# A change to a kernel

A Trainium2 kernel in raw Bass. Each change is traced through the code before it is run; then its result is given, and at the end why.

## The inputs

From the reference program:

~~~python
D_MODEL = 1024
BATCH = 1
SEQ = 512
DEPTH = 1
GRID_W = 64
CTX_LEN = 256
EPS = 1e-6
ROPE_BASE = 10000.0
Q_BLOCK = 128
N_MOD = 6
S5_WIDTH = D_MODEL // 4
S5_GROUP = 16
S5_GROUPS = S5_WIDTH // S5_GROUP
S5_STATE = 64
S5_DT_MIN = 0.001
S5_DT_MAX = 0.1
DIFF_HEADS = 4
DIFF_HEAD_DIM = 64
DIFF_V_DIM = 2 * DIFF_HEAD_DIM
DIFF_QK_WIDTH = DIFF_HEADS * 2 * DIFF_HEAD_DIM
DIFF_WIDTH = DIFF_HEADS * DIFF_V_DIM
DIFF_SCALE = DIFF_HEAD_DIM ** -0.5
MLA_HEADS = 4
MLA_Q_RANK = D_MODEL // 4
MLA_KV_RANK = D_MODEL // 8
MLA_NOPE = 64
MLA_ROPE = 32
MLA_V = 64
MLA_WIDTH = MLA_HEADS * MLA_V
MLA_SCALE = (MLA_NOPE + MLA_ROPE) ** -0.5
MIX_WIDTH = S5_WIDTH + DIFF_WIDTH + MLA_WIDTH
IN_SIZES = (S5_WIDTH, DIFF_QK_WIDTH, DIFF_QK_WIDTH, DIFF_WIDTH, MLA_Q_RANK, MLA_KV_RANK, MLA_ROPE)
IN_WIDTH = sum(IN_SIZES)
MOE_GROUPS = 4
MOE_PER_GROUP = 8
MOE_EXPERTS = MOE_GROUPS * MOE_PER_GROUP
MOE_TOP_K = 2
MOE_HIDDEN = D_MODEL // 2
kernel_name = "hybrid_s5_diffattn_mla_hmoe_dit"
~~~

The reference program's inputs, by name, type and shape:

~~~text
x: float32 [1, 512, 1024]
c: float32 [1, 1024]
ctx: float32 [1, 256, 1024]
c_ctx: float32 [1024]
w_mod: float32 [1, 1024, 6144]
b_mod: float32 [1, 6144]
norm_mix_g: float32 [1, 1024]
norm_ffn_g: float32 [1, 1024]
w_in: float32 [1, 1024, 2208]
s5_a_re: float32 [1, 2, 16, 64]
s5_a_im: float32 [1, 2, 16, 64]
s5_log_step: float32 [1, 2, 16]
s5_b_re: float32 [1, 2, 16, 64, 16]
s5_b_im: float32 [1, 2, 16, 64, 16]
s5_c_re: float32 [1, 2, 16, 16, 64]
s5_c_im: float32 [1, 2, 16, 16, 64]
s5_d: float32 [1, 256]
s5_w_glu: float32 [1, 256, 256]
s5_b_glu: float32 [1, 256]
diff_lambda: float32 [1, 4, 64]
diff_subln_g: float32 [1, 128]
mla_q_norm_g: float32 [1, 256]
mla_w_uq: float32 [1, 256, 384]
mla_kv_norm_g: float32 [1, 128]
mla_w_ukv: float32 [1, 128, 512]
w_out: float32 [1, 1024, 1024]
moe_w_group: float32 [1, 1024, 4]
moe_b_group: float32 [1, 4]
moe_w_router: float32 [1, 1024, 32]
moe_b_router: float32 [1, 32]
moe_w1: float32 [1, 32, 1024, 512]
moe_w3: float32 [1, 32, 1024, 512]
moe_w2: float32 [1, 32, 512, 1024]
final_norm_g: float32 [1024]
~~~

## The kernel

This version passes the check below. Parts that the changes do not touch are left out, as marked.

~~~python
import math
from contextlib import ExitStack
import concourse.bass as bass
from concourse import mybir
F32 = mybir.dt.float32
I32 = mybir.dt.int32
ALU = mybir.AluOpType
ACT = mybir.ActivationFunctionType
AX = mybir.AxisListType
P = 128
D = 1024
KD = D // P
# ... lines 13 to 15 left out
NLT = LAT // P
# ... lines 17 to 35 left out
TOPK = 2
NTRI = LAT * TOPK // 65
# ... lines 38 to 49 left out
    ins = [("in", Z_Q - S5W, S5W), ("in", Z_Q, 512), ("in", Z_K, 512), ("in", Z_M, Z_ALL - Z_M), ("in", Z_V, 512)]
    plan = mod(0) + ins + mod(1) + mod(2) + [("out", 0), ("out", 1)]
    return plan, [0, 1, 2, 0, 1, 2, 0, 1, 2] + [0, 1] * 4 + [2, 0]
def build(nc, a, out):
    ctx = ExitStack()
    sems = {}
    def sem(name):
        if name not in sems:
            sems[name] = ctx.enter_context(nc.semaphore(name))
        return sems[name]
# ... lines 60 to 66 left out
        def settle(self):
            self.eng.wait_ge(self.sem, self.n)
    with ctx:
        def sb(name, shape, dt=F32):
            return ctx.enter_context(nc.sbuf_tensor(name, shape, dt))
# ... lines 72 to 74 left out
        HTR = BIG[:, 12288:18432]
        QKV = sb("QKV", [P, 8192])
# ... lines 77 to 79 left out
        CST = sb("CST", [P, 3 * P])
        ident, ones, tri = CST[:, 0:P], CST[:, P:2 * P], CST[:, 2 * P:3 * P]
# ... lines 82 to 89 left out
        GM = sb("GM", [P, D])
# ... lines 91 to 96 left out
        sml = sb("sml", [P, 512])
# ... lines 98 to 106 left out
        epsb = sb("epsb", [P, 1])
# ... lines 108 to 117 left out
        PS = ctx.enter_context(nc.psum_tensor("PS", [P, 4096], F32))
        def bank(b, n=512, off=0):
            return PS[:, 512 * b + off:512 * b + off + n]
# ... lines 121 to 160 left out
        XN = QKV[:, 0:4096].rearrange("p (t d) -> p t d", t=NLT)
        lane1 = QKV[:, 6144:7168].rearrange("p (k t l) -> p k t l", k=TOPK, t=NLT)
        blk1 = QKV[:, 7168:7168 + 3 * NLT * NBLK].rearrange("p (t c b) -> p t c b", t=NLT, c=3)
        blk_of = [blk1[:, :, 0:2, :], S5Z[:, 11520:11520 + 2 * NLT * NBLK].rearrange("p (t c b) -> p t c b", t=NLT, c=2)]
        picked = lane1[:, 0].rearrange("p t l -> p (t l)")[:, 0:TOPK * NLT * NE].rearrange("p (k t e) -> p k t e", k=TOPK, t=NLT)
        GF = QKV[:, 4096:5120]
        fng = QKV[:, 5120:6144]
        ot1 = QKV[:, 6144:7168]
        hfT = HTR[:, 0:4096].rearrange("p (k t) -> p k t", k=KD)
        xhf = S5R[:, 0:4096].rearrange("p (t d) -> p t d", t=NLT)
        hg = MP[:, 6144:7168]
        hgT = QKV[:, 7168:8192].rearrange("p (k s) -> p k s", k=KD)
        ysb = QKV[:, 6144:7168]
        hid = GM[:, 0:512]
        hidT = GM[:, 512:1024].rearrange("p (k s) -> p k s", k=4)
        sg = wglu[:, :, :].rearrange("p k n -> p (k n)")
        rt = S5Z[:, 8192:11520]
        logit = rt[:, 0:144].rearrange("p (t e) -> p t e", t=NLT)
        rev = rt[:, 912:912 + NE]
        mask = rt[:, 144:272].rearrange("p (t e) -> p t e", t=NLT)
        oneh = rt[:, 272:528].rearrange("p (k t e) -> p k t e", k=TOPK, t=NLT)
        emsk = rt[:, 528:656].rearrange("p (t e) -> p t e", t=NLT)
        ra = rt[:, 656:784].rearrange("p (t e) -> p t e", t=NLT)
        rb = rt[:, 784:912].rearrange("p (t e) -> p t e", t=NLT)
        tri_inc, tri128 = rt[:, 1000:1032], rt[:, 1032:1064]
        fb_b, hb_b = rt[:, 1064:1192], rt[:, 1320:1448]
        fqh, endv, tots = rt[:, 2304:2307], rt[:, 2308:2311], rt[:, 2312:2315]
        nbt, left = rt[:, 1196:1200], rt[:, 1448:1449]
        cmpf, cmpq, cmph = rt[:, 1740:1740 + NBLK], rt[:, 2320:2320 + NBLK], rt[:, 1200:1200 + NBLK]
        triI128, rest128 = rt[:, 1504:1536], rt[:, 1536:1568]
        tdb, opp128, qb_b = rt[:, 2384:2512], rt[:, 2512:2544], rt[:, 2544:2672]
        cum = rt[:, 1640:1736].rearrange("p (t e) -> p t e", t=NLT - 1)
        virt, three, less1, kk, not_q, is_h, not_f, in_mix, in_q, quart, vw, vq = (
            rt[:, (1800 if i < 4 else 2424) + 64 * i:(1800 if i < 4 else 2424) + 64 * i + NBLK] for i in range(12))
        n3q, nq, n3f, end_q, n_fq, n_all, cq, cf = (rt[:, 2060 + i:2061 + i] for i in range(8))
        wexp, last2, lanes = rt[:, 1568:1569], rt[:, 1570:1571], rt[:, 3200:3328]
        goh = rt[:, 1260:1276].rearrange("p (t g) -> p t g", t=NLT)
        gra = rt[:, 1276:1292].rearrange("p (t g) -> p t g", t=NLT)
        gidxf = rt[:, 1292:1308].rearrange("p (t g) -> p t g", t=NLT)
        junk = S5R[:, 8960:9984]
        junk2 = HTR[:, 4096:5120]
        rp = MP[:, 5648:6672].rearrange("p (i n) -> p i n", i=4)
# ... lines 203 to 208 stand in the diff
        u_d = dram("u_d", [2 * P, CH, NCH])
        k_d = dram("k_d", [P, 2, KW])
        y_d = dram("y_d", [2 * P, CH, NCL])
        xh_d = dram("xh_d", [LAT, D])
        pair_d = dram("pair_d", [TOPK * LAT + 1, D])
        perm_d = dram("perm_d", [2, D])
        plan, slot_of = stream_plan()
        NL = len(plan)
        at = {what: n for n, what in enumerate(plan)}
        KH = KD // 2
        wbuf = [x.rearrange("p (m n) -> p m n", m=3) for x in (BIG[:, 0:12288], BIG[:, 12288:24576], S5Z[:, 0:12288])]
        def w13(side):
            return wbuf[side][:, 0:2].rearrange("p m (k h) -> p m k h", k=KD)
        def w2s(side):
            return wbuf[side][:, 2].rearrange("p (k d) -> p k d", k=4)
        def wslot(n, width=512):
            return W[:, slot_of[n], 0:KD * width].rearrange("p (k n) -> p k n", k=KD)
        def mslot(n):
            return W[:, slot_of[n], :].rearrange("p (k n) -> p k n", k=2)
        def before_in_slot(n):
            same = [m for m in range(n) if slot_of[m] == slot_of[n]]
            return same[-1] if same else None
        U_ORDER = (0, 2, 1, 3)
        ztiles = [("u", h) for h in U_ORDER]
        ztiles += [("q", t) for t in range(NCT, NT)] + [("k", t) for t in range(NT)] + [("m", t) for t in range(NT)]
        ztiles += [("v", t) for t in range(5)] + [("uq", 2), ("uq", 3), ("uq", 4), ("g", 0), ("g", 1), ("v", 5), ("uq", 5)]
        ztiles += [("kn", i) for i in range(4)] + [("nv", i) for i in range(3)]
        zi = {w: n for n, w in enumerate(ztiles)}
        turns = [w for w in ztiles if w[0] in ("q", "k", "m")] + [("uq", 2), ("uq", 3), ("kr", 0), ("uq", 4), ("uq", 5)]
        ti = {w: n for n, w in enumerate(turns)}
        blocks = [("d", h, t) for h in range(DH) for t in range(NLT)] + [("l", h, t) for h in range(MH) for t in range(NLT)]
        units = [(b, m) for b, w in enumerate(blocks) for m in range(2 if w[0] == "d" else 1)]
        unit0 = {b: min(u for u, (bb, _) in enumerate(units) if bb == b) for b in range(len(blocks))}
        NHD = DH + MH
        first_u = lambda b: unit0[b]
        last_u = lambda b: unit0[b] + (1 if blocks[b][0] == "d" else 0)
        ND = 2 * DH * NLT
        def unit_row(u):
            at0 = 1024 * (u % 3) if u < ND else 1024 * (u % 2)
            return PS[:, at0:at0 + TOK]
# ... lines 249 to 270 left out
        def _(sp):
            sp.dma_start(rows[R_C:R_C + 8], a["c"][0].rearrange("(r e) -> r e", e=P)).then_inc(sem("c_in"), 16)
            sp.dma_start(rows[R_CC:R_CC + 8], a["c_ctx"].rearrange("(r e) -> r e", e=P)).then_inc(sem("c_in"), 16)
            def load_tokens(t):
                src = a["ctx"][0, t * P:(t + 1) * P, :] if t < NCT else a["x"][0, (t - NCT) * P:(t - NCT + 1) * P, :]
                sp.dma_start(xs[:, t, :], src).then_inc(sem(f"tile_in{t}"), 16)
# ... lines 277 to 294 left out
            for t in range(NLT):
                sp.dma_start(XN[:, t, :], a["x"][0, t * P:(t + 1) * P, :]).then_inc(sem("xr_in"), 16)
            sp.dma_start(GF, a["b_mod"][0][F_G * D:(F_G + 1) * D].partition_broadcast(P)).then_inc(sem("gf_in"), 16)
            sp.wait_ge(sem("b7"), b7_n[("o", DH - 1)] + 1)
            sp.dma_start(fng, a["final_norm_g"].partition_broadcast(P)).then_inc(sem("fng_in"), 16)
# ... lines 300 to 361 left out
            for t in range(NLT):
                for k in range(TOPK):
                    sp.dma_start(yk_of[t][:, k, :], pair_d[k * LAT + t * P:k * LAT + (t + 1) * P, :]).then_inc(
                        sem(f"tile_in{t}"), 16)
            for t in range(NLT):
                sp.wait_ge(sem("fin"), t + 1)
                sp.dma_start(out[0, t * P:(t + 1) * P, :], XN[:, t, :]).then_inc(sem("out_done"), 16)
            sp.wait_ge(sem("out_done"), 16 * NLT)
        @block.gpsimd
        def _(pool):
            st = Chain(pool, "pool_steps")
            st(pool.memset(CST[:, 0:P], 0.0))
            st(pool.memset(ones, 1.0))
            st(pool.memset(epsb[:, :], EPS))
            st(pool.memset(held[:, :], 0.0))
            st.settle()
            pool.affine_select(out=ident, in_=ident, compare_op=ALU.not_equal, fill=1.0, base=0,
                               pattern=[[-1, P]], channel_multiplier=1).then_inc(sem("ident"), 1)
            st(pool.affine_select(out=tri, in_=ones, compare_op=ALU.is_gt, fill=0.0, base=0,
# ... lines 381 to 384 left out
            for half in range(2):
                r = slice(GRID_W * half, GRID_W * half + GRID_W)
# ... lines 387 to 399 left out
            pool.memset(epsb[:, :], EPS).then_inc(sem("consts"), 1)
# ... lines 401 to 412 left out
            small(GM[:, :], a["b_mod"][0][M_G * D:(M_G + 1) * D].partition_broadcast(P), "gm_in")
# ... lines 414 to 479 left out
            def scatter(b):
# ... lines 481 to 485 left out
                pool.indirect_dma_start(pair_d, bass.IndirectOffsetOnAxis(sidx[:, 0:1], 0), ysb, None,
                                        bounds_check=TOPK * LAT, oob_is_err=False).then_inc(sem("y_sc"), 16)
# ... lines 488 to 503 left out
        def _(pe):
            mm, tr = pe.matmul, pe.transpose
            pe.wait_ge(sem("ident"), 1)
            pe.wait_ge(sem("c_in"), 32)
            tr(bank(1, R_BMOD), rows[0:R_BMOD, :], ident[0:R_BMOD, 0:R_BMOD]).then_inc(sem("c_t"), 1)
            def ring_wait(n):
                pe.wait_ge(sem(f"ring_in{slot_of[n]}"), 16 * sum(slot_of[m] == slot_of[n] for m in range(n + 1)))
            def mod_rows(g, r, b):
                n = at[("mod", g, r)]
                ring_wait(n)
                for kk in range(2):
                    k = 2 * r + kk
                    for j in range(4):
                        ins = mm(PS[32 * j:32 * j + 32, 512 * b:512 * b + 512], silu_c[:, k, :],
                                 mslot(n)[:, kk, 512 * j:512 * j + 512], start=(k == 0), stop=(k == KD - 1))
                ins.then_inc(sem("mod_used"), 1)
            def turn_mod(g, b):
                pe.wait_ge(sem("modrow"), g + 1)
                for j in range(4):
                    ins = tr(bank(b, P, j * P), modrow_of[g][:, j * P:(j + 1) * P], ident)
                ins.then_inc(sem("modt"), 1)
            def turn_tokens(t):
# ... lines 526 to 529 left out
                for k in range(KD):
                    ins = tr(bank(2 * (t % 3) + k // 4, P, (k % 4) * P), xs[:, t, k * P:(k + 1) * P], ident)
# ... lines 532 to 535 left out
            tr(bank(0, NROW), rows[0:NROW, :], ident[0:NROW, 0:NROW]).then_inc(sem("cols_t"), 1)
            pe.wait_ge(sem("lsb"), 1)
            tr(bank(7, 16), lsb[:, :, :].rearrange("p g s -> p (g s)"), ident[0:16, 0:16]).then_inc(sem("ls_t"), 1)
# ... lines 539 to 553 left out
            for i in range(8):
                ins = tr(bank(6 + i // 4, P, (i % 4) * P), cn[:, i, :], ident)
# ... lines 556 to 567 left out
            def turn_tile(w):
# ... lines 569 to 574 left out
                if w[0] in ("q", "k"):
                    for h in range(DH):
                        ins = tr(bank(b, P, h * P), src[:, h * P:(h + 1) * P], ident)
                elif w[0] == "m":
                    lat = w[1] >= NCT
                    for j in range(0 if lat else 2, 3):
                        ins = tr(bank(b, P, j * P), src[:, j * P:(j + 1) * P], ident)
                else:
                    for h in range(MH):
                        ins = tr(PS[0:MQ, 512 * b + h * P:512 * b + (h + 1) * P], src[:, h * MQ:(h + 1) * MQ], ident)
                ins.then_inc(sem("turned"), 1)
            def turn_rope():
# ... lines 587 to 589 left out
                for t in range(NT):
                    ins = tr(PS[0:MR, 2048 + t * P:2048 + (t + 1) * P], KR[:, t, :], ident)
# ... lines 592 to 605 left out
            def project(kind, t):
                w = (kind, t)
                dst = z_bank(w)
                tok = slice(t * P, (t + 1) * P)
# ... lines 610 to 617 left out
                else:
                    pe.wait_ge(sem("turned_out"), ti[("m", t)] + 1)
                    lt = slice((t - NCT) * P, (t - NCT + 1) * P)
# ... lines 621 to 623 left out
            def s5_kernel(d):
# ... lines 625 to 630 left out
                for c in range(2):
                    for r in range(2):
                        for j in range(4):
                            q = 4 * c + j
                            ins = mm(PS[32 * j:32 * j + 32, 512 * 6 + c * P:512 * 6 + (c + 1) * P], BBar[:, r, q, :],
# ... lines 636 to 638 left out
            def s5_turn(d):
                pe.wait_ge(sem("pb"), d + 1)
                for c in range(4):
# ... lines 642 to 645 left out
                    for j in range(4):
                        r, q = divmod(4 * c + j, NPAIR)
                        ins = tr(bank(6 + c % 2, P, j * P), PB[:, r, q].rearrange("p i n -> p (i n)"), ident)
                    ins.then_inc(sem("pb_t"), 1)
            def s5_inputs(d, r):
                pe.wait_ge(sem("pbt"), 4 * (d + 1))
                pe.wait_ge(sem("u_in"), 16 * CH)
                for hq in range(2):
# ... lines 654 to 656 left out
                    for j in range(4):
                        q = 4 * hq + j
                        for g2 in range(2):
                            at0 = 512 * (6 + hq) + j * NCH
                            ins = mm(PS[NS * g2:NS * g2 + NS, at0:at0 + NCH],
                                     PBT[:, r, q, NS * g2:NS * g2 + NS], UU[:, 2 * q + g2, :], start=True, stop=True)
                    ins.then_inc(sem("bu"), 1)
            def s5_outputs(d):
# ... lines 665 to 674 left out
                for r in range(2):
                    for q in range(NPAIR):
                        for g2 in range(2):
                            s = slice(NS * g2, NS * g2 + NS)
# ... lines 679 to 772 left out
            def scores(u):
# ... lines 774 to 777 left out
                if kind == "d":
                    s, kt, qt = slice(DHD * m, DHD * m + DHD), KT, QT
                else:
                    s, kt, qt = slice(0, MQ), MKT, MQT
# ... lines 782 to 785 left out
            def turn_probs(b, dst, ks):
                for i, k in enumerate(ks):
                    kind, h, t = blocks[b]
                    src = pbuf[:, 2 * (b % 2) + (1 if kind == "d" else 0), :]
                    ins = tr(PS[:, dst + i * P:dst + (i + 1) * P], src[:, k * P:(k + 1) * P], ident)
# ... lines 791 to 814 left out
            def pair_values(hd, c):
                for k in range(NT):
                    for j in range(2):
                        v0 = MV * (hd - DH - 1 + j)
                        ins = mm(PS[MV * j:MV * j + MV, 3072:3584][:, c], MVV[:, k, v0:v0 + MV], pT[:, j, k, c],
                                 start=(k == 0), stop=(k == NT - 1))
                return ins
            def squares(h):
                bank7(("ss", h))
                pe.wait_ge(sem("sq"), h + 1)
                for t in range(NLT):
                    ins = mm(bank(7, 1, t), sq[:, t * P:(t + 1) * P], ones[:, 0:1], start=True, stop=True)
                ins.then_inc(sem("b7"), 1)
            def roots(h):
                bank7(("root", h))
                pe.wait_ge(sem("diag"), h + 1)
                mm(bank(7), ones, sq, start=True, stop=True).then_inc(sem("b7"), 1)
            def wide(term, half):
                bank7(("wide", term, half))
                q = 32 * (2 * (term % 2) + half)
                mm(bank(7), ones[q:q + 1, :], modrow_of[term // 2][q:q + 1, :], start=True, stop=True).then_inc(sem("b7"), 1)
# ... lines 836 to 858 left out
            for b in range(NBD, len(blocks)):
# ... lines 860 to 867 left out
                if b == 4 * (DH + 2):
                    pe.wait_ge(sem("pt_out"), turned_n(b - 1))
                    pair_values(DH + 1, slice(0, LAT)).then_inc(sem("o_l"), 1)
                if b == len(blocks) - 3:
                    pe.wait_ge(sem("b6_free"), 1)
                if b >= len(blocks) - 3:
                    t = b - len(blocks) + 3
                    pe.wait_ge(sem("pt_out"), turned_n(b - 1))
                    pair_values(NHD - 1, slice(t * P, (t + 1) * P))
                if b == len(blocks) - 1:
                    pe.wait_ge(sem("probs"), len(units) - 1)
                    ring_wait(at[("out", 0)])
                    out_part(0, range(KD - 1))
                turn_whole(b)
            wide(F_G, 0)
            out_part(1, range(KD - 1))
            wide(F_G, 1)
            pe.wait_ge(sem("pt_out"), turned_n(len(blocks) - 1))
            pair_values(NHD - 1, slice(3 * P, 4 * P)).then_inc(sem("o_l"), 1)
            out_part(2, range(KD - 1))
            pe.wait_ge(sem("b6_free"), 2)
            def turn_normed(t):
                pe.wait_ge(sem("xhf"), t + 1)
                if t >= 2:
                    pe.wait_ge(sem("hfT_a"), t - 1)
                    pe.wait_ge(sem("hfT_d"), t - 1)
                for k in range(KD):
                    ins = tr(bank(4 + 2 * (t % 2) + k // 4, P, (k % 4) * P), xhf[:, t, k * P:(k + 1) * P], ident)
                ins.then_inc(sem("xhf_tr"), 1)
            for i in range(3):
                out_part(i, (KD - 1,))
            for i in range(3, 2 * NLT):
                if i >= 4:
                    pe.wait_ge(sem("xn"), i - 3)
                if i == NLT:
                    ring_wait(at[("out", 1)])
                out_part(i, range(KD))
                if i > NLT:
                    turn_normed(i - NLT - 1)
            pe.wait_ge(sem("xn"), 5)
            for t in range(NLT):
                if t == NLT // 2:
                    turn_normed(NLT - 1)
                pe.wait_ge(sem("hfT_a"), t + 1)
                pe.wait_ge(sem("hfT_d"), t + 1)
                for k in range(KD):
# ... lines 914 to 922 stand in the diff
                ins = mm(PS[0:NE, 2560:2561], mask[:, t, :], ones[:, 0:1], start=(t == 0), stop=(t == NLT - 1))
            ins.then_inc(sem("cnt"), 1)
            mm(bank(6, P), tri, mask.rearrange("p t e -> p (t e)"), start=True, stop=False)
            warm(1)
            pe.wait_ge(sem("cum"), 1)
            mm(bank(6, 96, 32), ones, cum.rearrange("p t e -> p (t e)"), start=False, stop=False)
            mm(bank(4, P), ones, tri, start=True, stop=True)
            warm(1)
            pe.wait_ge(sem("nb"), 1)
            ends = PS[0:NE, 2568:2571]
            mm(PS[:, 2564:2567], ones[0:NE, :], fqh[0:NE, :], start=True, stop=True)
            mm(ends, tri_inc[0:NE, :], fqh[0:NE, :], start=True, stop=False)
            mm(ends[:, 1:2], ones[0:NE, 0:NE], fqh[0:NE, 0:1], start=False, stop=False)
            mm(ends[:, 2:3], ones[0:NE, 0:NE], fqh[0:NE, 0:1], start=False, stop=False)
            mm(ends[:, 2:3], ones[0:NE, 0:NE], fqh[0:NE, 1:2], start=False, stop=True).then_inc(sem("ends"), 1)
            mm(bank(6, P).rearrange("p (t e) -> p t e", t=NLT), fb_b[0:NE, :], tri128[0:NE, :].unsqueeze(1).to_broadcast([NE, NLT, NE]),
               start=False, stop=True)
            mm(bank(6, NE, 128), fb_b[0:NE, :], triI128[0:NE, :], start=True, stop=True)
            mm(bank(6, NE, 160), fb_b[0:NE, :], rest128[0:NE, :], start=True, stop=False)
            mm(bank(6, NE, 160), qb_b[0:NE, :], tri128[0:NE, :], start=False, stop=True)
            mm(bank(6, NE, 192), qb_b[0:NE, :], opp128[0:NE, :], start=True, stop=False)
            mm(bank(6, NE, 192), hb_b[0:NE, :], tri128[0:NE, :], start=False, stop=True)
            mm(bank(6, NE, 224), hb_b[0:NE, :], ident[0:NE, 0:NE], start=True, stop=True).then_inc(sem("place"), 1)
            warm(8)
            for k in range(TOPK):
                pe.wait_ge(sem("spread"), k + 1)
                for t in range(NLT):
                    ins = mm(bank(5, 2 * NBLK), lane1[:, k, t, :], blk_of[k][:, t].rearrange("p c b -> p (c b)"),
                             start=(k == 0 and t == 0), stop=(k == TOPK - 1 and t == NLT - 1))
                ins.then_inc(sem("filled"), 1)
            pe.wait_ge(sem("cmp"), 1)
            mm(PS[0:1, 3584:3584 + NBLK], ones[0:NE, 0:1], cmph[0:NE, :], start=True, stop=False)
            mm(PS[0:1, 3584:3584 + NBLK], wexp[0:NE, :], cmpq[0:NE, :], start=False, stop=False)
            mm(PS[0:1, 3584:3584 + NBLK], wexp[0:NE, :], cmpf[0:NE, :], start=False, stop=True).then_inc(sem("bt"), 1)
            warm(3)
            pe.wait_ge(sem("routed"), 1)
# ... lines 959 to 961 left out
            def turn_rows(b):
# ... lines 963 to 966 left out
                for k in range(KD):
                    ins = tr(bank(k // 4, P, (k % 4) * P), hg.rearrange("p (q k) -> p k q", k=KD)[:, k, :], ident)
                ins.then_inc(sem("hg_tr"), 1)
            def up(b, size, side, nth):
# ... lines 971 to 974 left out
                for piece in range(2):
                    pe.wait_ge(sem(f"w13_in{piece}{side}"), 32 * nth)
                    for k in range(KH * piece, KH * (piece + 1)):
                        if size == "quarter":
                            few = hgT[:, k, 64:128].rearrange("p (x b) -> p x b", b=2)[:, :, 0]
                            for n in range(4):
                                w, m = divmod(n, 2)
                                ins = mm(PS[32 * n:32 * n + 32, 1024:1280], few,
                                         w13(side)[:, w, k, 256 * m:256 * m + 256], start=(k == 0), stop=(k == KD - 1))
                            continue
                        for m in range(2):
                            if size == "half":
                                r = slice(64 * m, 64 * m + 64)
                                ins = mm(PS[r, 1024:1536].rearrange("p (m h) -> p m h", m=2), hgT[:, k, 64:128],
# ... lines 989 to 992 left out
            def turn_hid(b, size):
                pe.wait_ge(sem("hid"), b + 1)
                for k in range(4 if size == "full" else 2):
                    m, f = divmod(k, 2)
                    ins = tr(bank(4, P, k * P), hid[:, 256 * m:256 * m + 256].rearrange("p (q f) -> p f q", f=2)[:, f, :], ident)
                ins.then_inc(sem("hid_t"), 1)
            def down(b, size, side, nth):
                pe.wait_ge(sem("hidT"), b + 1)
                pe.wait_ge(sem(f"w2_in{side}"), 16 * nth)
                if not isinstance(b, int) or b >= 1:
                    pe.wait_ge(sem("ysb"), 2 * b)
                if size != "full":
                    for k in range(4):
                        for n in range(2):
                            ins = mm(PS[64 * n:64 * n + 64, 2560:3072], hidT[:, k % 2, 64 * (k // 2):64 * (k // 2) + 64],
                                     w2s(side)[:, k, 512 * n:512 * (n + 1)], start=(k == 0), stop=(k == 3))
                else:
                    for n in range(2):
                        for k in range(4):
                            ins = mm(bank(5 + n), hidT[:, k, :], w2s(side)[:, k, 512 * n:512 * (n + 1)], start=(k == 0), stop=(k == 3))
                ins.then_inc(sem("w2_used"), 1)
            def step(i, j, size, size_before):
                b, side = 3 * i - 2 + j, (1 + j) % 3
                up(b, size, side, i + 1 if j == 2 else i)
                turn_rows(b + 1)
                down(b - 1, size_before, j, i)
                turn_hid(b, size)
            warm(3)
            turn_rows(0)
            warm(2)
            up(0, "half", 0, 1)
            turn_rows(1)
            turn_hid(0, "half")
            with pe.Fori(1, mixed + 1) as i:
                step(i, 0, "half", "half")
                step(i, 1, "full", "half")
                step(i, 2, "quarter", "full")
            with pe.Fori(mixed + 1, small + 1) as i:
                for j in range(3):
                    step(i, j, "quarter", "quarter")
            with pe.Fori(small + 1, last + 1) as i:
# ... lines 1034 to 1039 stand in the diff
            def small(dst, src, name):
                act.dma_start(dst, src).then_inc(sem(name), 16)
            def vec(ap, n):
                return ap.rearrange("(r e) -> r e", e=P)[0:n]
            small(rows[R_BMOD:R_BMOD + 48], vec(a["b_mod"][0], 48), "rows_in")
            act.wait_ge(sem("c_cols"), 1)
            A(silu_t[:, :], cols[:, 0:16], ACT.Sigmoid).then_inc(sem("sig_c"), 1)
            small(rows[R_GMIX:R_GMIX + 8], vec(a["norm_mix_g"][0], 8), "rows_in")
            small(rows[R_GFFN:R_GFFN + 8], vec(a["norm_ffn_g"][0], 8), "rows_in")
            small(rows[R_SD:R_SD + 2], vec(a["s5_d"][0], 2), "rows_in")
            small(rows[R_BGLU:R_BGLU + 2], vec(a["s5_b_glu"][0], 2), "rows_in")
            small(rows[R_QN:R_QN + 2], vec(a["mla_q_norm_g"][0], 2), "rows_in")
            small(rows[R_KVN:R_KVN + 1], vec(a["mla_kv_norm_g"][0], 1), "rows_in")
            small(rows[R_SUB:R_SUB + 1], vec(a["diff_subln_g"][0], 1), "rows_in")
            small(rows[R_ARE:R_ARE + 16], a["s5_a_re"][0].rearrange("d (q g) p -> (d q) (g p)", g=2), "rows_in")
            small(rows[R_AIM:R_AIM + 16], a["s5_a_im"][0].rearrange("d (q g) p -> (d q) (g p)", g=2), "rows_in")
            act.wait_ge(sem("consts"), 1)
            ajk = Chain(act, "act_steps")
            def root_ms(src, n, dst, what, jnk):
                ajk(A(jnk, src, ACT.Square, accum_out=dst))
                ajk.settle()
                A(dst, dst, ACT.Sqrt, scale=1.0 / n, bias=epsb[:, 0:1]).then_inc(sem(what), 1)
            def mod_copy(g, b):
                act.wait_ge(sem("mod_used"), KD // 2 * (g + 1))
                A(modrow_of[g], bank(b), ACT.Copy).then_inc(sem("modrow"), 1)
            def squares_of(t):
                act.wait_ge(sem(f"tile_in{t}"), 16)
                root_ms(xs[:, t, :], D, sml[:, t:t + 1], "x_ms", junk)
            act.wait_ge(sem("turns"), 1)
            A(turn[:, 2], turn[:, 0], ACT.Sin, scale=TWO_PI_DOWN).then_inc(sem("rope_t"), 1)
            A(turn[:, 1], turn[:, 1], ACT.Sin, scale=TWO_PI_DOWN).then_inc(sem("rope_t"), 1)
            act.wait_ge(sem("ls_t"), 1)
            A(s5p[:, 0, :], bank(7, 16), ACT.Exp).then_inc(sem("step"), 1)
            act.wait_ge(sem("lam_s"), 1)
            A(sml[:, 490:492], sml[:, 490:492], ACT.Exp).then_inc(sem("lam_e"), 1)
            act.wait_ge(sem("ars"), 1)
# ... lines 1076 to 1095 left out
            def turn_out(w):
# ... lines 1097 to 1101 left out
                lt = slice((t - NCT) * P, (t - NCT + 1) * P)
                tok = slice(t * P, (t + 1) * P)
# ... lines 1104 to 1109 left out
                elif kind == "kr":
                    act.wait_ge(sem("y_out"), 16 * CH)
                    for h in range(MH):
                        ins = A(MKT[MN:MQ, h, :], PS[0:MR, 2048:2048 + TOK], ACT.Copy)
# ... lines 1114 to 1131 left out
            def squares_of_m(t):
# ... lines 1133 to 1139 left out
                if t >= NCT:
                    A(sml[:, 16 + t:17 + t], sml[:, 16 + t:17 + t], ACT.Sqrt, scale=1.0 / QRANK, bias=epsb[:, 0:1])
                A(sml[:, 24 + t:25 + t], sml[:, 24 + t:25 + t], ACT.Sqrt, scale=1.0 / KVRANK, bias=epsb[:, 0:1]).then_inc(
# ... lines 1143 to 1192 left out
            def probs_out(b, src0, ks, n):
# ... lines 1194 to 1201 left out
                A(pT[:, hd % 2, ks.start:ks.stop, t * P:(t + 1) * P],
                  PS[:, src0:src0 + len(ks) * P].rearrange("p (k q) -> p k q", k=len(ks)), ACT.Copy).then_inc(sem("pt_out"), 1)
# ... lines 1204 to 1238 left out
            for t in range(NLT):
                act.wait_ge(sem("xn"), NLT + t + 1)
                root_ms(XN[:, t, :], D, sml[:, 32 + t:33 + t], "xn_ms", junk2)
# ... lines 1242 to 1251 left out
            A(wts[:, 4, :], wts[:, 4, :], ACT.Exp).then_inc(sem("e_exp"), 1)
# ... lines 1253 to 1264 left out
                    ins = A(hgT[:, k, :], bank(0, P, k * P), ACT.Identity, scale=fcp[:, 0, k:k + 1], bias=fcp[:, 1, k:k + 1])
                ins.then_inc(sem("hgT_a"), 1)
            def silu(b, size):
                act.wait_ge(sem("w13_used"), 2 * b + 2)
                if not isinstance(b, int) or b >= 1:
                    act.wait_ge(sem("hid"), b)
                if size == "quarter":
                    A(sg[64:128, 0:256], PS[0:64, 1024:1280], ACT.Silu).then_inc(sem("sg"), 1)
                else:
                    n = 256 if size == "half" else 512
                    A(sg[:, 0:n], bank(2, n), ACT.Silu).then_inc(sem("sg"), 1)
            def hidden_T(b, size):
                act.wait_ge(sem("hid_t"), b + 1)
                if not isinstance(b, int) or b >= 1:
                    act.wait_ge(sem("w2_used"), b)
                if size == "quarter":
                    for f in range(2):
                        ins = A(hidT[:, f, :].rearrange("p (x b) -> p x b", b=2)[:, :, 0], bank(4, 64, P * f + 64), ACT.Copy)
                    ins.then_inc(sem("hidT"), 1)
                else:
                    n = 2 if size == "half" else 4
                    A(hidT[:, 0:n, :].rearrange("p k s -> p (k s)"), bank(4, n * P), ACT.Copy).then_inc(sem("hidT"), 1)
            def step(b, size):
                silu(b, size)
                rows_T(b + 1)
                hidden_T(b, size)
            act.wait_ge(sem("slots"), 2)
            rows_T(0)
            step(0, "half")
            with act.Fori(1, mixed + 1) as i:
                for j, size in enumerate(("half", "full", "quarter")):
                    step(3 * i - 2 + j, size)
            with act.Fori(mixed + 1, small + 1) as i:
                for j in range(3):
                    step(3 * i - 2 + j, "quarter")
            with act.Fori(small + 1, last + 1) as i:
# ... lines 1301 to 1308 stand in the diff
            st = Chain(dve, "dve_steps")
            tt, ts, stt, cp = V.tensor_tensor, V.tensor_scalar, V.scalar_tensor_tensor, V.tensor_copy
            def bc(ap, n, axis):
                x = ap.unsqueeze(axis)
                shape = list(x.shape)
                shape[axis] = n
                return x.to_broadcast(shape)
            def fraction(x, tmp):
                st(ts(tmp, x, MAGIC, MAGIC, ALU.add, ALU.subtract))
                st.settle()
                st(tt(x, x, tmp, ALU.subtract))
                st.settle()
            st(V.memset(silu_c[:, :, :], 0.0))
            st.settle()
            dve.wait_ge(sem("c_t"), 1)
            cp(cols[:, 0:R_BMOD], bank(1, R_BMOD)).then_inc(sem("c_cols"), 1)
            dve.wait_ge(sem("c_cols"), 1)
            dve.wait_ge(sem("sig_c"), 1)
            tt(silu_c[:, :, 0:2], silu_t[:, :].rearrange("p (v k) -> p k v", v=2),
               cols[:, 0:16].rearrange("p (v k) -> p k v", v=2), ALU.mult).then_inc(sem("silu_c"), 1)
            dve.wait_ge(sem("consts"), 1)
            st(cp(pos_f[:, :, :], pos_i[:, :, :]))
            st(cp(mul_f[:, :, :], mul_i[:, :, :]))
            st(cp(io_f[:, :], io_i))
            st(cp(tok_f[:, :], tok_i))
            st(V.memset(none[:, :], float(SLOT_NONE)))
            st.settle()
            st(V.memset(none[0:1, 0:1], 0.0))
            st(V.memset(none[0:1, 1:2], float(TOPK * LAT + 1)))
            st.settle()
            for axis in range(2):
                for f0, nf, o in ((0, 16, 16 * axis), (16, 8, 32 + 8 * axis)):
                    st(tt(turn[:, 0, :, o:o + nf], bc(pos_f[:, axis, :], nf, 2), bc(freq[:, f0:f0 + nf], NLT, 1), ALU.mult))
            st.settle()
            fraction(turn[:, 0], turn[:, 1])
            st(ts(turn[:, 1], turn[:, 0], 0.25, None, ALU.add))
            st.settle()
            fraction(turn[:, 1], turn[:, 2])
            cp(sml[:, 501:502], epsb[:, :]).then_inc(sem("turns"), 1)
# ... lines 1348 to 1392 left out
            for v in range(2):
                st(stt(gmc[:, :, v], modc[:, 8 * M_SC:8 * M_SC + 8, v], 1.0, cols[:, R_GMIX:R_GMIX + 8],
                       ALU.add, ALU.mult))
            st.settle()
            cp(sml[:, 500:501], epsb[:, :]).then_inc(sem("gmc"), 1)
# ... lines 1398 to 1405 left out
            ctv = PS[:, 3072:4096].rearrange("p (i q g n) -> p i q g n", i=8, q=4, g=2)
            for g2 in range(2):
                s = slice(NS * g2, NS * g2 + NS)
# ... lines 1409 to 1422 left out
            def s5_setup(d, between=lambda i: None):
# ... lines 1424 to 1435 left out
                cp(sml[:, 502:503], epsb[:, :]).then_inc(sem("ang"), 1)
# ... lines 1437 to 1471 left out
                for g2 in range(2):
                    s = slice(NS * g2, NS * g2 + NS)
                    for r in range(2):
                        st(cp(BBar[s, r, :, GRP * g2:GRP * (g2 + 1)], bb[r][s]))
                def times_powers(dst, x0, k0, nk, negate):
# ... lines 1477 to 1488 left out
                    if negate:
                        st(stt(dst[1].rearrange("p q k n -> p (q k n)"), a0.rearrange("p q k n -> p (q k n)"), -1.0,
# ... lines 1491 to 1499 left out
                cp(sml[:, 504:505], epsb[:, :]).then_inc(sem("cl"), 1)
                between(2)
                times_powers([PB[:, 0], PB[:, 1]], bb, k0, CH, False)
                cp(sml[:, 503:504], epsb[:, :]).then_inc(sem("pb"), 1)
# ... lines 1504 to 1508 left out
            def s5_scan(d):
# ... lines 1510 to 1547 left out
                cp(sml[:, 505:506], epsb[:, :]).then_inc(sem("hh"), 1)
# ... lines 1549 to 1572 left out
            def evacuate(w):
# ... lines 1574 to 1617 left out
                if n is not None:
                    cp(sml[:, 506:507], epsb[:, :]).then_inc(sem("qr"), 1)
                cp(sml[:, 507:508], epsb[:, :]).then_inc(sem("z_free"), 1)
# ... lines 1621 to 1644 left out
            for h in range(2):
                st(stt(YT[:, h], UT[:, h, :, NCC:], cols[:, R_SD + h:R_SD + h + 1], YT[:, h], ALU.mult, ALU.add))
# ... lines 1647 to 1660 left out
            cp(sml[:, 511:512], epsb[:, :]).then_inc(sem("qr"), 1)
# ... lines 1662 to 1664 left out
            for mo in range(2):
# ... lines 1666 to 1668 left out
                cp(sml[:, 509 + mo:510 + mo], epsb[:, :]).then_inc(sem("z_free"), 1)
# ... lines 1670 to 1677 left out
            stt(gfc[:, :], modc[:, 8 * F_SC:8 * F_SC + 8, 0], 1.0, cols[:, R_GFFN:R_GFFN + 8], ALU.add,
# ... lines 1679 to 1682 left out
            def combine(b):
# ... lines 1684 to 1698 left out
                stt(p1, p1, sml[:, 209 + u:210 + u], p0, ALU.mult, ALU.add).then_inc(sem("pc"), 1)
            def diagonal(h):
                dve.wait_ge(sem("b7"), b7_n[("root", h - 1) if h >= 1 else ("ss", DH - 1)] + 1)
                tt(sq.rearrange("p (t n) -> p t n", t=NLT), bc(ident, NLT, 1), bc(ssq[:, NLT * h:NLT * h + NLT], P, 2),
                   ALU.mult).then_inc(sem("diag"), 1)
            def sums_of_squares(h):
# ... lines 1705 to 1713 left out
                cp(sml[:, 508:509], epsb[:, :]).then_inc(sem("ssq"), 1)
            def add_wide(term, half):
                dve.wait_ge(sem("b7"), b7_n[("wide", term, half)] + 1)
                dve.wait_ge(sem("gm_in" if term == M_G else "gf_in"), 16)
                g = (GM if term == M_G else GF)[:, 512 * half:512 * half + 512]
# ... lines 1719 to 1722 left out
            for b in range(len(blocks)):
# ... lines 1724 to 1739 left out
                if b in root_at:
                    h = root_at[b]
                    dve.wait_ge(sem("b7"), b7_n[("root", h)] + 1)
                    stt(mix[:, 2 + h, :], mix[:, 2 + h, :], sml[:, 494:495], bank(7), ALU.mult, ALU.mult).then_inc(
# ... lines 1744 to 1750 left out
            def add_mixer(i):
                half, t = divmod(i, NLT)
                c = slice(512 * half, 512 * half + 512)
                dve.wait_ge(sem("op"), i + 1)
                tmp = ot1[:, 512 * (i % 2):512 * (i % 2) + 512]
                st(tt(tmp, bank(i % 4), GM[:, c], ALU.mult))
                st.settle()
                tt(XN[:, t, c], XN[:, t, c], tmp, ALU.add).then_inc(sem("xn"), 1)
# ... lines 1759 to 1761 left out
            for t in range(NLT):
# ... lines 1763 to 1766 left out
                ts(xhf[:, t, :], XN[:, t, :], sml[:, 36 + t:37 + t], None, ALU.mult).then_inc(sem("xhf"), 1)
# ... lines 1768 to 1774 left out
            st(ts(tri_inc[0:NE, :], ident[0:NE, 0:NE], 1.0, None, ALU.mult))
# ... lines 1776 to 1778 left out
            st(ts(wexp[0:NE], ident[0:NE, NE - 1:NE], -float(NE), 1.0, ALU.mult, ALU.add))
# ... lines 1780 to 1788 left out
            st(stt(vw, three, -3.0, io_f[:, :], ALU.mult, ALU.add))
# ... lines 1790 to 1795 left out
            st(tt(last2[0:NE], ident[0:NE, NE - 2:NE - 1], ident[0:NE, NE - 1:NE], ALU.add))
# ... lines 1797 to 1803 left out
            def first_max(dst, x, n, top, tmp):
# ... lines 1805 to 1810 left out
                st(V.tensor_reduce(wts[:, 7, :], tmp, AX.X, ALU.max))
                st.settle()
                st(tt(dst, bc(rev[:, 0:n], NLT, 1), bc(wts[:, 7, :], n, 2), ALU.is_equal))
                st.settle()
            gl, el = logit[:, :, 0:NGR], logit[:, :, NGR:]
            first_max(goh, gl, NGR, wts[:, 2, :], gra)
            tt(gra, gl, bc(wts[:, 2, :], NGR, 2), ALU.subtract).then_inc(sem("g_in"), 1)
# ... lines 1818 to 1823 left out
            first_max(oneh[:, 0], emsk, NE, wts[:, 5, :], ra)
            st(stt(emsk, oneh[:, 0], -2e30, emsk, ALU.mult, ALU.add))
            st.settle()
            first_max(oneh[:, 1], emsk, NE, wts[:, 6, :], ra)
            tt(mask, oneh[:, 0], oneh[:, 1], ALU.add).then_inc(sem("mask"), 1)
            tt(wts[:, 4, :], wts[:, 6, :], wts[:, 5, :], ALU.subtract).then_inc(sem("e_in"), 1)
# ... lines 1830 to 1835 left out
            cnt = PS[0:NE, 2560:2561]
# ... lines 1837 to 1841 left out
            st(tt(fqh[0:NE, 0:1], left[0:NE], ident[0:NE, 0:1], ALU.max))
            st.settle()
            st(stt(left[0:NE], fqh[0:NE, 0:1], -float(P), cnt, ALU.mult, ALU.add))
            st(cp(fb_b[0:NE, :], fqh[0:NE, 0:1].to_broadcast([NE, P])))
            st.settle()
            st(stt(fqh[0:NE, 2:3], left[0:NE], 32.0, last2[0:NE], ALU.is_gt, ALU.max))
            st.settle()
            st(stt(fqh[0:NE, 1:2], left[0:NE], 0.0, fqh[0:NE, 2:3], ALU.is_gt, ALU.is_gt))
# ... lines 1850 to 1853 left out
            st(cp(tots, PS[:, 2564:2567]))
            st(cp(endv[0:NE], PS[0:NE, 2568:2571]))
# ... lines 1856 to 1863 left out
            st(stt(vw, not_f, tf, kk, ALU.mult, ALU.add))
# ... lines 1865 to 1877 left out
            st(stt(cq, n3q, 1.0, nq, ALU.add, ALU.subtract))
            st(stt(vw, is_h, nq, vw, ALU.mult, ALU.add))
# ... lines 1880 to 1882 left out
            st(stt(vq, in_q, cq, less1, ALU.mult, ALU.add))
            st(tt(cf, tf, cq, ALU.add))
            st.settle()
            st(stt(virt, vw, cf, vq, ALU.subtract, ALU.add))
            st.settle()
            st(stt(vw, virt, n_fq, quart, ALU.is_ge, ALU.mult))
            st.settle()
            st(stt(virt, vw, 256.0, virt, ALU.mult, ALU.add))
# ... lines 1891 to 1907 left out
            pos, blk = rb[:, 0:TOPK, 0:NLT], rb[:, TOPK:2 * TOPK, 0:NLT]
            st(tt(picked, oneh, bc(emsk, TOPK, 1), ALU.mult))
# ... lines 1910 to 1916 left out
            st(stt(pos, blk, -float(P), pos, ALU.mult, ALU.add))
            st.settle()
            dve.wait_ge(sem("e_exp"), 3)
            for k in range(TOPK):
# ... lines 1921 to 1928 left out
                cp(sml[:, 508 + k:509 + k], epsb[:, :]).then_inc(sem("spread"), 1)
# ... lines 1930 to 1933 left out
            dve.wait_ge(sem("filled"), TOPK)
# ... lines 1935 to 1938 left out
            lower, upper = slice(0, 64), slice(64, 128)
            st(stt(slots[lower, :, 0], empty[upper], none[upper, 0:1], got[upper, 0, :], ALU.mult, ALU.add))
            stt(slots[upper, :, 0], empty[lower], none[lower, 0:1], got[lower, 0, :], ALU.mult, ALU.add).then_inc(sem("slots"), 1)
            st(stt(row, empty, none[:, 1:2], got[:, 1, :], ALU.mult, ALU.add))
            st.settle()
            stt(slots[:, :, 1], row, -1.0, got[:, 0, :], ALU.add, ALU.add).then_inc(sem("slots"), 1)
            dve.wait_ge(sem("g_exp"), 1)
            dve.wait_ge(sem("e_exp"), 1)
            st(V.tensor_reduce(wts[:, 3, :], gra, AX.X, ALU.add))
            st(ts(wts[:, 2, :], wts[:, 4, :], 1.0, None, ALU.add))
            st.settle()
            st(tt(wts[:, 3, :], wts[:, 3, :], wts[:, 2, :], ALU.mult))
            st.settle()
            st(V.reciprocal(wts[:, 0, :], wts[:, 3, :]))
            st.settle()
            st(tt(wts[:, 1, :], wts[:, 4, :], wts[:, 0, :], ALU.mult))
            st(stt(left[0:1], tf[0:1], -2.0, n_all[0:1], ALU.mult, ALU.add))
            st(stt(n3q[0:1], n3q[0:1], 1.0 / 3.0, tf[0:1], ALU.mult, ALU.add))
# ... lines 1957 to 1971 left out
            ts(btab[:, 0:NBLK], PS[0:1, 3584:3584 + NBLK], float(NE - 1), None, ALU.min).then_inc(sem("routed"), 1)
# ... lines 1973 to 1983 left out
            def hidden(b, size):
                dve.wait_ge(sem("sg"), b + 1)
                if size == "quarter":
                    tt(hid[64:128, 0:256], sg[64:128, 0:256], PS[64:128, 1024:1280], ALU.mult).then_inc(sem("hid"), 1)
                elif size == "half":
                    tt(hid[:, 0:256], sg[:, 0:256], bank(2, 256, 256), ALU.mult).then_inc(sem("hid"), 1)
                else:
                    tt(hid, sg, bank(3), ALU.mult).then_inc(sem("hid"), 1)
            def results(b, size):
                dve.wait_ge(sem("w2_used"), b + 1)
                if not isinstance(b, int) or b >= 1:
                    dve.wait_ge(sem("y_sc"), 16 * b)
                for n in range(2):
                    c = slice(512 * n, 512 * n + 512)
                    if size != "full":
                        r = slice(64 * n, 64 * n + 64)
                        tt(ysb[0:64, c], PS[r, 2560:3072], GF[r, c], ALU.mult).then_inc(sem("ysb"), 1)
                    else:
                        tt(ysb[0:64, c], PS[64:128, 2560 + 512 * n:3072 + 512 * n], GF[64:128, c], ALU.mult)
                        tt(ysb[64:128, c], PS[0:64, 2560 + 512 * n:3072 + 512 * n], GF[0:64, c], ALU.mult).then_inc(sem("ysb"), 1)
            def step(b, size, size_before):
                hidden(b, size)
                rows_T(b + 1)
                results(b - 1, size_before)
            rows_T(0)
            hidden(0, "half")
            rows_T(1)
            with dve.Fori(1, mixed + 1) as i:
                step(3 * i - 2, "half", "half")
                step(3 * i - 1, "full", "half")
                step(3 * i, "quarter", "full")
            with dve.Fori(mixed + 1, small + 1) as i:
                for j in range(3):
                    step(3 * i - 2 + j, "quarter", "quarter")
            with dve.Fori(small + 1, last + 1) as i:
                for j in range(3):
                    step(3 * i - 2 + j, "half", "half")
            results(3 * last, "half")
            def last_root(t):
                dve.wait_ge(sem("f_ms"), t + 1)
# ... lines 2024 to 2042 stand in the diff
        "moe_b_group", "moe_w_router", "moe_b_router", "moe_w1", "moe_w3", "moe_w2", "final_norm_g"]
def kernel(**inputs):
    import numpy as _np
    import concourse.bacc as _bacc
    from concourse import mybir as _mybir
    from concourse.bass_utils import run_bass_kernel_spmd as _run
    nc = _bacc.Bacc("TRN2", target_bir_lowering=False, num_devices=1)
    arrays, args = {}, {}
    for name in _INS:
        v = _np.ascontiguousarray(inputs[name])
        arrays[f"in_{name}"] = v
        args[name] = nc.dram_tensor(f"in_{name}", v.shape, _mybir.dt.from_np(v.dtype), kind="ExternalInput").ap()
    out = nc.dram_tensor("out", (1, LAT, D), F32, kind="ExternalOutput").ap()
    build(nc, args, out)
    r = _run(nc, [arrays], core_ids=[0])
    return r.results[0]["out"]
~~~

## The check

Each version is built for the chip and then run in the instruction-level simulator with its race detector on. The run must end, and the outputs must be finite and agree with the reference within bounds. A version can fail by a data race, a semaphore race, a deadlock, NaN or inf, wrong values, a read of memory that it has not written, or a refusal by the build. The simulator fills memory that was never written with NaN and refuses most reads of bytes that still belong to an earlier tile.

## Change 1, to the kernel above

~~~diff
--- before.py
+++ after.py
@@ -203,6 +203,8 @@
         jk = MP[:, 6672:6928]
         wts = sb("wts", [P, 8, NLT])
         fcp = sb("fcp", [P, 2, KD])
+        diag = GM[:, 0:512].rearrange("p (t k c) -> p t k c", t=NLT // 2, k=TOPK)
+        sum_of = {0: PS[:, 3072:4096], 2: PS[:, 1024:2048]}
         yk_of = [buf[:, 2048 * i:2048 * i + 2048].rearrange("p (k d) -> p k d", k=TOPK) for buf in (MP, HTR) for i in range(2)]
         def dram(name, shape, dt=F32):
             return nc.dram_tensor(name, shape, dt).ap()
@@ -914,9 +916,9 @@
                     ins = mm(bank(0, NGR + NE, t * (NGR + NE)), hfT[:, k, t * P:(t + 1) * P], wrt[:, k, :],
                              start=(k == 0), stop=(k == KD - 1))
             ins.then_inc(sem("logits"), 1)
-            def warm(n):
+            def warm(n, b=3):
                 for _ in range(n):
-                    mm(bank(3, 3 * P), ones, CST[:, 0:3 * P], start=True, stop=True)
+                    mm(bank(b, 3 * P), ones, CST[:, 0:3 * P], start=True, stop=True)
             warm(5)
             pe.wait_ge(sem("mask"), 1)
             for t in range(NLT):
@@ -1034,6 +1036,19 @@
                 for j in range(3):
                     step(i, j, "half", "half")
             down(3 * last, "half", 0, last + 1)
+            warm(12, 7)
+            pe.wait_ge(sem("diag"), 1)
+            for t in sum_of:
+                for n in range(2):
+                    c = slice(512 * n, 512 * n + 512)
+                    mm(sum_of[t][:, c], ident, XN[:, t, c], start=True, stop=False)
+            for t in sum_of:
+                pe.wait_ge(sem(f"tile_in{t}"), 16 + 16 * TOPK)
+                for k in range(TOPK):
+                    for n in range(2):
+                        c = slice(512 * n, 512 * n + 512)
+                        ins = mm(sum_of[t][:, c], diag[:, t // 2, k, :], yk_of[t][:, k, c], start=False, stop=(k == TOPK - 1))
+                ins.then_inc(sem("summed"), 1)
         @block.scalar
         def _(act):
             A = nc.scalar.activation
@@ -1301,8 +1316,8 @@
                 for j in range(3):
                     step(3 * i - 2 + j, "half")
             for t in range(NLT):
-                act.wait_ge(sem("x_out"), t + 1)
-                root_ms(XN[:, t, :], D, sml[:, 40 + t:41 + t], "f_ms", junk2)
+                act.wait_ge(sem("summed" if t in sum_of else "x_out"), t // 2 + 1)
+                root_ms(sum_of[t] if t in sum_of else XN[:, t, :], D, sml[:, 40 + t:41 + t], "f_ms", junk2)
         @block.vector
         def _(dve):
             V = nc.vector
@@ -2024,19 +2039,30 @@
                 V.reciprocal(sml[:, 44 + t:45 + t], sml[:, 40 + t:41 + t]).then_inc(sem("f_root"), 1)
             def finish(t):
                 dve.wait_ge(sem("f_root"), t + 1)
-                stt(XN[:, t, :], XN[:, t, :], sml[:, 44 + t:45 + t], fng, ALU.mult, ALU.mult).then_inc(sem("fin"), 1)
-            dve.wait_ge(sem("fng_in"), 16)
-            for t in range(NLT):
+                stt(XN[:, t, :], sum_of[t] if t in sum_of else XN[:, t, :], sml[:, 44 + t:45 + t], fng, ALU.mult, ALU.mult).then_inc(
+                    sem("fin"), 1)
+            def add_pairs(t):
                 dve.wait_ge(sem(f"tile_in{t}"), 16 + 16 * TOPK)
                 y0, y1 = yk_of[t][:, 0, :], yk_of[t][:, 1, :]
                 st(stt(XN[:, t, :], y0, wts[:, 0, t:t + 1], XN[:, t, :], ALU.mult, ALU.add))
                 st.settle()
                 stt(XN[:, t, :], y1, wts[:, 1, t:t + 1], XN[:, t, :], ALU.mult, ALU.add).then_inc(sem("x_out"), 1)
-                if t >= 1:
-                    last_root(t - 1)
-                    finish(t - 1)
-            last_root(NLT - 1)
-            finish(NLT - 1)
+            for t in sum_of:
+                for k in range(TOPK):
+                    st(ts(diag[:, t // 2, k, :], ident, wts[:, k, t:t + 1], None, ALU.mult))
+            st.settle()
+            cp(sml[:, 510:511], epsb[:, :]).then_inc(sem("diag"), 1)
+            dve.wait_ge(sem("fng_in"), 16)
+            add_pairs(1)
+            last_root(0)
+            finish(0)
+            last_root(1)
+            finish(1)
+            add_pairs(3)
+            last_root(2)
+            finish(2)
+            last_root(3)
+            finish(3)
 _INS = ["x", "c", "ctx", "c_ctx", "w_mod", "b_mod", "norm_mix_g", "norm_ffn_g", "w_in", "s5_a_re", "s5_a_im",
         "s5_log_step", "s5_b_re", "s5_b_im", "s5_c_re", "s5_c_im", "s5_d", "s5_w_glu", "s5_b_glu", "diff_lambda",
         "diff_subln_g", "mla_q_norm_g", "mla_w_uq", "mla_kv_norm_g", "mla_w_ukv", "w_out", "moe_w_group",
~~~

### Trace

1. The diff, in order.
   - Names: `diag = GM[:, 0:512]` viewed as [t/2, k, c] (2 x 2 x 128 = 512 columns). `sum_of[0]` is PS 3072:4096 (banks 6, 7) and `sum_of[2]` is PS 1024:2048 (banks 2, 3).
   - PE: `warm(n, b=3)` gains a bank argument.
   - PE tail: `warm(12, 7)`, a wait on `diag` at 1, four identity matmuls from XN, waits on `tile_in0` and `tile_in2` at 48, eight matmuls from `diag` and `yk_of`, and two increments of `summed`.
   - ACT tail: waits on `summed` for t = 0, 2 and on `x_out` for t = 1, 3, then squares from PSUM or XN.
   - DVE tail: `finish` reads `sum_of[t]` for even t, and `add_pairs` serves t = 1 and 3. Four `ts` writes fill `diag`, then a copy to `sml[:, 510:511]` increments `sem("diag")`.

2. Is bank 7 free for `warm(12, 7)`? Its last printed use is the block table at `PS[0:1, 3584:...]`, read by the DVE `ts(btab...)` that increments `routed`. PE has passed `pe.wait_ge(sem("routed"), 1)`. The warm result is then overwritten by a `start=True` matmul on the same queue, and matmuls complete in program order. Closed.

3. Is bank 6 free? Only `down` with size "full" writes bank 6 in the expert loops. The last call is `down(3 * last, "half", ...)`, which writes 2560:3072 (bank 5). It waits for `ysb` at 2*3*last, so all earlier `results` have read bank 6. The DVE read of bank 5 in `results(3*last)` can overlap the new matmuls, but those write banks 7, 6, 2 and 3. No shared bank.

4. Are banks 2 and 3 free? `up(3*last)` wrote bank 2. ACT's `silu` read it before `sg`, and DVE's `hidden` read it before `hid` reached 3*last+1. PE waits for that value in `turn_hid` before the last `down`. Closed by `pe.wait_ge(sem("hid"), b + 1)`.

5. Does XN hold a stable value for the identity matmuls? The XN writes by `add_mixer` end at `xn` = 8. DVE issues `xhf` after them, and `turn_normed(3)` waits for `xhf` at 4. The next printed write to XN[:, 0] or XN[:, 2] is `finish`, behind `f_root`, ACT's `f_ms` and `summed`. `add_pairs` now touches only t = 1 and 3.

6. Are the operands legal? Each matmul has 128 stationary columns and 512 fp32 moving columns, one bank per output. Each bank gets `start=True` from ident, then k = 0, then k = 1 with stop. `finish` has one PSUM tensor, one SBUF pointer scalar and one SBUF tensor. ACT may read two adjacent banks. The `diag` bytes lie inside GM, so no space grows.

7. Counts on ACT: t = 0 waits `summed` >= 1, t = 1 waits `x_out` >= 1, t = 2 waits `summed` >= 2, t = 3 waits `x_out` >= 2. DVE does `add_pairs(1)` before root 0 and `add_pairs(3)` before root 2. PE needs nothing from DVE's tail except `diag`. `fin` rises in the order 0, 1, 2, 3, which SP expects. No cycle appears.

8. GM[:, 0:512] is also `hid`. Could DVE's diagonal writes overwrite `hid` while PE still transposes it? DVE writes after `results(3*last)`, which waits for `w2_used` at 3*last+1. That is raised by the last `down`, issued after the last `turn_hid`, and matmuls finish in order. The write-after-read side is closed.

9. Does PE's `pe.wait_ge(sem("diag"), 1)` order the new reads after DVE's writes? `sem(name)` returns `sems[name]`, one object per name. That name is already in use: `diagonal(h)` ends in `.then_inc(sem("diag"), 1)`, and PE's `roots(h)` does `pe.wait_ge(sem("diag"), h + 1)`. Over the differential heads h = 0..3 the attention phase brings the semaphore to 4. The calls of `diagonal` and `roots` are in left-out lines, but DVE waits for `b7_n[("root", h)] + 1` and uses the root result, so they do run. No printed line clears a semaphore. The new increment makes the value 5, while the new wait asks for 1, which was met long before the MoE. The wait holds nothing back.

10. Could another wait supply the order? Before reading `diag[:, t // 2, k, :]`, PE waits for `tile_in{t}` at 48. The loads behind it come from `pair_d`, filled by the scatters; the last scatter takes `ysb` from DVE's `results(3*last)`. The lines that gate SP and the pool are left out, but the natural source is that `ysb` increment. DVE's four `ts` writes to `diag` come after `results(3*last)` in its program, so an edge from `results` does not cover them. The only increment that follows the writes and precedes any read is the copy to `sml[:, 510:511]`, on `sem("diag")`. The `x_out` and `fin` increments follow the writes too, but PE waits for neither.

11. What follows in time? DVE may well finish four [128,128] multiplies while the scatter and the loads travel, since each DMA has about 2 µs fixed cost. The values may then be right. The accesses remain unordered all the same: DVE writes GM[:, 0:512] and PE reads the same bytes as stationary operand. A race detector judges the ordering and not the luck of timing.

12. Could this count as a semaphore race instead? All increments of `diag` come from DVE in order, so the 1 is met by a definite early increment, and PE's earlier waits at 1..4 were already satisfied. The wait itself is not ambiguous; it is stale. The fault shows on the data in GM.

13. Weighing: banks, counts, aliases and operands close. The reused name `diag` leaves the write of the diagonal matrices and PE's read unordered on every schedule. Neither a deadlock nor NaN is expected before it. The forecast is a reported data race on GM[:, 0:512] between DVE's `ts(diag...)` and PE's matmuls; wrong values would be the next possibility if the detector missed it.

Verdict before the run: it fails with a data race (chance of passing: 5 in 100).

### Result

The version failed with a data race.

~~~text
RaceCondition: Single-core race (core 0)
READ(GM) without proper synchronization with prior op WRITE(GM) which is DVE instruction #1056, but this READ is only synchronized with DVE instructions through #1055.
Prior Instruction I-5414 : DVE TensorScalarPtr out=[dt.float32@GM_set:[[1024, 128], [1, 128]]] in=[dt.float32@CST_set:[[384, 128], [1, 128]], dt.float32@wts_set:[[32, 128], [1, 1]]] op0=AluOpType.mult reverse0=False op1=AluOpType.bypass reverse1=False apply_transpose=False is_tensor_scalar_addr=False is_scalar_tensor_tensor=False is_tensor_tensor_scan=False negate_second_output=False  update:S[dve_steps]++1
Current Instruction I-3014 :  PE Matmult wait:S[tile_in0]>=48 out=[dt.float32@PS_set+3072:[[4096, 128], [1, 512]]] in=[dt.float32@BIG_set+18432:[[25600, 128], [1, 512]], dt.float32@GM_set:[[1024, 128], [1, 128]]] start_tensor_calc=False stop_tensor_calc=False tile_size=(128, 128) tile_position=(0, 0) 
~~~

## Trying a fix

Step 9 found this fault. WRITE #1056 is the first DVE `ts` into `diag` on GM; the PE read is ordered only through #1055, with `tile_in0` at 48. The stale `diag` wait adds nothing. A separate semaphore for the diagonal matrices is needed, on both sides.

~~~diff
--- before.py
+++ after.py
@@ -1038,5 +1038,5 @@
             down(3 * last, "half", 0, last + 1)
             warm(12, 7)
-            pe.wait_ge(sem("diag"), 1)
+            pe.wait_ge(sem("pair_diag"), 1)
             for t in sum_of:
                 for n in range(2):
@@ -2052,5 +2052,5 @@
                     st(ts(diag[:, t // 2, k, :], ident, wts[:, k, t:t + 1], None, ALU.mult))
             st.settle()
-            cp(sml[:, 510:511], epsb[:, :]).then_inc(sem("diag"), 1)
+            cp(sml[:, 510:511], epsb[:, :]).then_inc(sem("pair_diag"), 1)
             dve.wait_ge(sem("fng_in"), 16)
             add_pairs(1)
~~~

The new semaphore gets one increment, from the copy behind `st.settle()`, so PE reads GM only after all four writes. DVE raises it before any tail wait, hence no cycle. One more semaphore must fit under the 256 on the core, of which some are reserved, and the printed names suggest it does. The first race may hide another among `sum_of`, XN and the left-out lines, but the printed waits close those accesses. Chance of passing: 88 in 100.

The patched version passed the check.

The pass confirms the cure: the fresh name supplies the missing edge; the patched version was not run on a chip. It gives up one semaphore and no part of the change. "A separate semaphore ... is needed" is false: waiting for `DH + 1` on `diag` would likely serve. "before any tail wait" is false: `st.settle()` waits first, on DVE's own steps. "reads GM only after" holds for `diag`; `hid` is read earlier. "the printed waits close those accesses" says too much: a printed wait cannot be shown to close an access in a left-out line, and for those lines, as for the name `pair_diag` being unused there, the try rests on the pass.

## Why change 1 failed

The rule comes from the code: `sem(name)` returns one semaphore per name, so a wait is worth only as much as the increments that can meet it. Before the change these lines needed no such edge: DVE added the pairs itself, in its own `st` chain, and PE had no reads in the tail. The skill's architecture page says that engines synchronise only through semaphores, so a chip has the same missing order. It could multiply by old `hid` bytes, though DMA latency may hide this (not run).

The trace in hindsight. Step 9 decided it. Step 10 rightly set the edge of `tile_in0` at `results(3*last)`, though that link rested on left-out lines, as do the calls behind the value 4 in step 9. One statement in step 10 is false: "The only increment that follows the writes and precedes any read". Each `ts` goes through `st` and raises `dve_steps` itself, as the message shows, but PE waits on no `dve_steps` in the printed lines. Step 12 was right to rule out a semaphore race: the late increment is ordered after those that the wait counted, which makes it safe for the wait and useless as an edge. The patched version leaves the bank, count and alias lines of steps 2 to 8 as they were.

To carry over. When a change adds a wait on a named semaphore in a kernel where a name returns one shared object, search for every earlier increment of that name and compare its running count with the new wait value.
